# A change to a kernel

A Trainium2 kernel in raw Bass. Each change is traced through the code before it is run; then its result is given, and at the end why.

## The inputs

From the reference program:

~~~python
D_MODEL = 1024
BATCH = 1
SEQ = 256
DEPTH = 2
HEAD_DIM = 64
ATTN_Q_HEADS = 8
ATTN_KV_HEADS = 2
ATTN_GROUP = ATTN_Q_HEADS // ATTN_KV_HEADS
ATTN_WIDTH = ATTN_Q_HEADS * HEAD_DIM
ATTN_KV_WIDTH = ATTN_KV_HEADS * HEAD_DIM
WINDOW = 128
ATTN_BLOCK = 128
RWKV_HEADS = 8
RWKV_WIDTH = RWKV_HEADS * HEAD_DIM
DECAY_LORA = 64
ICLR_LORA = 64
GATE_LORA = 128
RWKV_SIZES = (RWKV_WIDTH, RWKV_WIDTH, RWKV_WIDTH, DECAY_LORA, ICLR_LORA, GATE_LORA)
RWKV_COLS = sum(RWKV_SIZES)
RWKV_LN_EPS = 64e-5
RET_HEADS = 8
RET_WIDTH = RET_HEADS * HEAD_DIM
RET_CHUNK = 128
ROPE_BASE = 10000.0
N_BRANCH = 3
IN_SIZES = (ATTN_WIDTH, ATTN_KV_WIDTH, ATTN_KV_WIDTH, RWKV_COLS,
            RET_WIDTH, RET_WIDTH, RET_WIDTH, RET_WIDTH, N_BRANCH * D_MODEL)
IN_WIDTH = sum(IN_SIZES)
D_FF = -((-8 * D_MODEL) // (3 * 256)) * 256
NORM_EPS = 1e-6
DEPTH_2 = 1
MIX_WIDTH = D_MODEL
MLSTM_WIDTH = MIX_WIDTH // 2
MLSTM_HEADS = 4
MLSTM_HEAD_DIM = MLSTM_WIDTH // MLSTM_HEADS
MLSTM_CHUNK = 128
def setup_inputs(seed=0):
    out = dict(first_inputs(seed))
    for name, value in second_inputs(seed + 1).items():
        if name != "x":
            out[name + "_2"] = value
    return out
def setup_inputs(seed=0):
    import zlib
    import numpy as np
    out = dict(_drawn_inputs(seed))
    spreads = {}
    factors = {'attn_q_norm_g': 8.0,
     'attn_k_norm_g': 8.0,
     'attn_sinks': 29.424,
     'rwkv_w2': 8.0,
     'rwkv_k_k': 7.343,
     'rwkv_k_a': 4.51,
     'rwkv_lnx_g': 4.644,
     'rwkv_lnx_b': 4.991,
     'b_ada_2': 2.696,
     'g_mix_2': 5.49,
     'conv_qk_b_2': 34.292,
     'mlstm_norm_g_2': 8.0,
     'conv_hy_b_2': 3.012,
     'hy_freq_2': 5.851,
     'hyena_norm_g_2': 8.0,
     'g_ffn_2': 5.645,
     'g_final_2': 8.007}
    for name, (base, spread) in spreads.items():
        noise = np.random.default_rng([zlib.crc32(name.encode()), seed]).standard_normal(out[name].shape)
        drawn = base * np.exp(spread * noise) if base else spread * noise
        out[name] = jnp.asarray(drawn.astype(out[name].dtype))
    for name, factor in factors.items():
        out[name] = (out[name] * factor).astype(out[name].dtype)
    return out
~~~

## The kernel

This version passes the check below. Parts that the changes do not touch are left out, as marked.

~~~python
import math
from contextlib import ExitStack
import numpy as np
import concourse.bass as bass
import concourse.mybir as mybir
from concourse.alu_op_type import AluOpType as ALU
F32 = mybir.dt.float32
U32 = mybir.dt.uint32
F32R = mybir.dt.float32r
ACT = mybir.ActivationFunctionType
AX = mybir.AxisListType.X
P = 128
T = 256
TT = T // P
D = 1024
KD = D // P
LAYERS = 2
HD = 64
HEADS = 8
# ... lines 20 to 29 left out
B_AK, B_AV, B_R, B_K, B_V, B_LORA, B_GD, B_AQ, B_RQ, B_RK, B_RV, B_RG, B_GATE = (
    0, 1, 2, 6, 10, 14, 15, 16, 20, 24, 28, 32, 36)
RW_BLOCKS = 14
H2, DH2 = 4, 128
EXPERTS, CAP, F_E = 16, 32, 2048
IN2 = 3600
RING, SLOT = 3, 4096
# ... lines 37 to 39 left out
LAYER_SLOTS, TWO_SLOTS, EXPERT_SLOTS = 45, 12, 12
# ... lines 41 to 66 left out
BASE_LEVEL, LEVELS = 5, 7
BLOCK = 1 << BASE_LEVEL
# ... lines 69 to 71 left out
C_ID, C_ONES, C_BD, C_PERM, C_DUP, C_COS, C_SIN = 0, 128, 256, 384, 512, 768, 1024
# ... lines 73 to 78 left out
C_N = C_HALF + 2
# ... lines 80 to 82 left out
D_CS, D_CI, D_MASK, D_Z, D_SEL, D_IOTA, D_TOK, D_NT = 0, 1024, 2048, 3072, 3328, 3840, 4096, 4098
D_WORK, D_N = 3840, 4100
# ... lines 85 to 92 left out
def layer_constants():
# ... lines 94 to 98 left out
    half = HD // 2
# ... lines 100 to 158 left out
def pack_second(a):
    rows = lambda v: np.concatenate([v, np.zeros((P - v.shape[0],) + v.shape[1:], v.dtype)], axis=0)
    b = a["b_in_2"][0]
    bias = np.concatenate([b[:2048], b[2064:]])
# ... lines 163 to 168 left out
def build(nc, io):
    ctx = ExitStack()
    with ctx:
# ... lines 172 to 181 left out
        xT = sb("xT", [P, KD, T])
        hT = sb("hT", [P, KD, T])
        con = sb("con", [P, C_N])
# ... lines 185 to 189 left out
        tri = sb("tri", [P, 2 * TT * HEADS * P])
# ... lines 191 to 195 left out
        bias = sb("bias", [P, 4])
        PS = ctx.enter_context(nc.psum_tensor("PS", [P, 8, 512], F32))
        def w_(at, *dims):
            n = 1
            for d in dims:
                n *= d
            v = work[:, at:at + n]
            if len(dims) == 2:
                v = v.rearrange("p (a b) -> p a b", b=dims[1])
            if len(dims) == 3:
                v = v.rearrange("p (a b c) -> p a b c", b=dims[1], c=dims[2])
            if len(dims) == 4:
                v = v.rearrange("p (a b c d) -> p a b c d", b=dims[1], c=dims[2], d=dims[3])
            return v
        def banks(at, n, *dims):
            v = PS[:, at:at + n, :].rearrange("p a b -> p (a b)")
            if dims:
                m = 1
                for d in dims:
                    m *= d
                v = v[:, 0:m]
            if len(dims) == 2:
                v = v.rearrange("p (a b) -> p a b", b=dims[1])
            if len(dims) == 3:
                v = v.rearrange("p (a b c) -> p a b c", b=dims[1], c=dims[2])
            return v
        ident, ones, bd = con[:, C_ID:C_ID + P], con[:, C_ONES:C_ONES + P], con[:, C_BD:C_BD + P]
        perm = con[:, C_PERM:C_PERM + P]
        epsc, lnxc, onec = bias[:, 0:1], bias[:, 1:2], bias[:, 2:3]
# ... lines 225 to 232 left out
        GT, Y = w_(7168, HB, T), w_(8192, HB, T)
# ... lines 234 to 306 left out
        c2 = w_(12288, D_WORK)
        c3 = cond.rearrange("p k n -> p (k n)")[:, 0:D_N - D_WORK]
        p2 = w_(16384, P2_N)
        wrt = lora[:, 256:384].rearrange("p (k e) -> p k e", e=EXPERTS)
# ... lines 311 to 314 left out
        FILT, KF = w_(0, TT, 4, 512), w_(4096, TT, 2, 2, 512)
        HYW3, DELTA = w_(8192, 2048), w_(10240, 2048)
        YF = w_(10240, TT, 2, 512)
        TMP = w_(8192, 4, 512)
# ... lines 319 to 326 stand in the diff
        ACOL = small[:, 0:16].rearrange("p (d t h) -> p d t h", t=TT, h=H2)
        gs1, gs2 = small[:, 16:24], small[:, 24:32]
        QK2, HX2 = proj[:, 28:36, :], proj[:, 36:48, :]
        tok_high, tok_low = rounded("tok_high", "proj", 0, [TT, D]), rounded("tok_low", "proj", 49 * T, [TT, D])
        XS = proj[:, 8:24, :].rearrange("p e (k s) -> p e k s", s=CAP)
        XSE = proj[:, 24, :].rearrange("p (k s) -> p k s", s=CAP)
        PICK = rounded("pick", "proj", 25 * T, [TT, 512])
        GE = proj[:, 29, :]
        flat = lambda a: proj[:, a:a + 2, :].rearrange("p a b -> p (a b)")
        HSE, HE, HTE, YE = flat(32), flat(34), flat(36), flat(38)
        AFF = proj[0:EXPERTS, 40, :]
        DIAG = flat(42)
        LOG = proj[:, 44, 0:32].rearrange("p (t e) -> p t e", e=EXPERTS)
        VAL, IDXU, IDXF = proj[0:EXPERTS, 45, 0:32], proj[0:EXPERTS, 45, 32:64], proj[0:EXPERTS, 45, 64:96]
        REP = proj[0:EXPERTS, 46, :].rearrange("p (a r s) -> p a r s", r=4, s=CAP)
        IG = proj[:, 47, 0:32].rearrange("p (a e) -> p a e", e=EXPERTS)
        ST4 = proj[:, 47, 32:64]
        ZERO = proj[:, 48, 0:P]
        SQ2, STD2, RSTD2 = proj[:, 48:56, :], proj[:, 40, :], proj[:, 41, :]
        E2F = w_(0, 4, T)
        G_STAT = stat[:, 0:4 * TT]
        more_slots = w_(0, 4, SLOT)
        YE2 = flat(30)
        def expert_slot(m):
# ... lines 351 to 353 left out
            return tri[:, 0:SLOT] if at == RING else more_slots[:, at - RING - 1, :]
        def place_full(m):
            return place_sems[PLACES[m % RING_E]]
        def expert_full(pair, m):
            return PLACE_BASE[PLACES[m % RING_E]] + 32 * (PAIR * EXPERT_SLOTS // RING_E * pair + m // RING_E + 1)
        names2 = """two_loaded f_hid f_arg f_sin f_abs f_win f_h f_filt f_sum kf_ready kf_out
            sq2 ss2 std2 h2_ready act2 dve2 conv_ready conv_act gate_rows ln_rows rows_ready em_rows
            m_tr m_out m_s m_em m_emo m_arg m_exp m_w m_num m_h
            z_tr z_out u2_ready yf_ready yt_ready z_ready2 r_sq r_ss r_std r_rs r_wide cat_ready
            tok2 tok2_out tok2_low rt_logit rt_max rt_exp rt_prob rt_tr topk_done ix_ready ix_out diag_ready row_ready pick_ready xs_psum xs_out
            expert_slots xs_staged ge_ready hs_ready he_ready ht_ready ht_out ye_ready scattered
            moe_sum vec2 out_done place6 place7 h2_scaled z_conv""".split()
        again = list(L.values())
        S = {n: again[i - 1] if 0 < i <= len(again) else sem(n) for i, n in enumerate(names2)}
        (two_loaded, f_hid, f_arg, f_sin, f_abs, f_win, f_h, f_filt, f_sum, kf_ready, kf_out,
         sq2, ss2, std2, h2_ready, act2, dve2, conv_ready, conv_act, gate_rows, ln_rows, rows_ready, em_rows,
         m_tr, m_out, m_s, m_em, m_emo, m_arg, m_exp, m_w, m_num, m_h,
         z_tr, z_out, u2_ready, yf_ready, yt_ready, z_ready2, r_sq, r_ss, r_std, r_rs, r_wide, cat_ready,
         tok2, tok2_out, tok2_low, rt_logit, rt_max, rt_exp, rt_prob, rt_tr, topk_done, ix_ready, ix_out, diag_ready, row_ready, pick_ready, xs_psum, xs_out,
         expert_slots, xs_staged, ge_ready, hs_ready, he_ready, ht_ready, ht_out, ye_ready, scattered,
         moe_sum, vec2, out_done, place6, place7, h2_scaled, z_conv) = (S[n] for n in names2)
        BASE2 = START + LAYERS * LAYER_BLOCKS
        FULL2 = 32 * LAYERS * LAYER_SLOTS // RING
        place_sems = ring_full + [place6, place7]
        PLACE_BASE = [FULL2 + 32 * 5, FULL2 + 32 * 3, FULL2 + 32 * 4] + [0] * (RING_E - RING)
        def out_place(n):
            return (2, 2, 0, 0)[n]
        def out_full(n):
# ... lines 382 to 384 left out
        def second_sync(sp, load, by_rows):
            for n in range(TWO_SLOTS):
                if n < RING:
                    sp.wait_ge(block_done, BASE2 - (RING - 1 - n))
                elif n < 8:
                    sp.wait_ge(block_done, BASE2 + 2 * (n - RING + 1))
                else:
                    sp.wait_ge(block_done, BASE2 + 12 + 2 * ((n - 8) // 2))
# ... lines 393 to 396 left out
                else:
                    s, half = out_place(n - 8), n % 2
# ... lines 399 to 411 left out
            for m in range(PAIR * EXPERT_SLOTS):
                if m == 1:
                    sp.wait_ge(block_done, BASE2 + 16)
                elif m == 2:
                    sp.wait_ge(yt_ready, 4)
                elif m == 5:
                    sp.wait_ge(r_ss, 2)
                elif m == 6:
                    sp.wait_ge(block_done, BASE2 + 18)
                elif m == 7:
                    sp.wait_ge(block_done, BASE2 + 20)
                elif m >= RING_E:
                    sp.wait_ge(expert_slots, EXPERT_SLOTS + m - RING_E + 1)
                    sp.sem_inc(slot_freed, 1)
                expert_load(m // EXPERT_SLOTS, m % EXPERT_SLOTS, m)
            with sp.Fori(1, EXPERTS // PAIR - 1) as pair:
                for m in range(PAIR * EXPERT_SLOTS):
                    sp.wait_ge(expert_slots, PAIR * EXPERT_SLOTS * pair + EXPERT_SLOTS + m - RING_E + 1)
                    sp.sem_inc(slot_freed, 1)
                    expert_load(PAIR * pair + m // EXPERT_SLOTS, m % EXPERT_SLOTS, m)
            for m in range(PAIR * EXPERT_SLOTS):
                sp.wait_ge(expert_slots, EXPERT_SLOTS * (EXPERTS - PAIR) + EXPERT_SLOTS + m - RING_E + 1)
                sp.sem_inc(slot_freed, 1)
                e, n = EXPERTS - PAIR + m // EXPERT_SLOTS, m % EXPERT_SLOTS
                if e == EXPERTS - 1 and n >= 10:
                    expert_half(e, n - 10, m)
# ... lines 438 to 448 stand in the diff
            nt = nc.tensor
            def norm_sums(n, lo=0, hi=KD):
                for k in range(lo, hi):
                    if k % 2 == 0:
                        pe.wait_ge(sq2, 4 * (n - 1) + k // 2 + 1)
                    mm = nt.matmul(PS[:, 2, 0:T], ones, SQ2[:, k, :], start=(k == 0), stop=(k == KD - 1))
                if hi == KD:
                    mm.then_inc(ss2, 1)
            def four_columns(bank, src, signal):
                for b in range(4):
                    for t in range(TT):
                        c = TT * b + t
                        mm = nt.matmul(PS[:, bank, c:c + 1], src[:, b, P * t:P * (t + 1)], ones[:, 0:1], start=True, stop=True)
# ... lines 462 to 469 left out
            def product(q, weight, moving, kn, n_blocks=2, m=P, scaled=None):
                if q >= 2:
                    if q - 2 < 16:
                        pe.wait_ge(act2, q - 1)
                    else:
                        pe.wait_ge(dve2, q - 17)
                for b in range(n_blocks):
                    for k in range(kn):
                        if b == 0 and scaled is not None:
                            pe.wait_ge(h2_ready, scaled + k + 1)
                        mm = nt.matmul(PS[0:m, q % 2, T * b:T * (b + 1)], weight(b, k), moving(k), start=(k == 0), stop=(k == kn - 1))
                mm.then_inc(block_done, 1)
            def project(lo, hi, scaled=None):
                for q in range(lo, hi):
                    n, half = q // 2, q % 2
# ... lines 485 to 497 left out
            def filter_spectra(lo, hi):
                for i in range(lo, hi):
                    o, s, kt = i // 4, i // 2 % 2, i % 2
                    if i >= 4:
                        pe.wait_ge(kf_out, i - 3)
                    for t in range(TT):
                        mm = nt.matmul(PS[:, 4 + i % 4, :], CS[:, t, s, P * kt:P * (kt + 1)], FILT[:, t, 2 * o + s, :], start=(t == 0), stop=(t == 1))
                    mm.then_inc(kf_ready, 1)
# ... lines 506 to 521 left out
            def mlstm():
# ... lines 523 to 536 left out
                pe.wait_ge(conv_act, 1)
                pe.wait_ge(m_out, 3)
                for h in range(H2):
# ... lines 540 to 543 left out
                    nt.matmul(PS[:, 4, :], sel, EMR[0:H2, :, :].rearrange("p a b -> p (a b)"), start=True, stop=True).then_inc(m_em, 1)
# ... lines 545 to 558 left out
            def hyena():
                for o in range(2):
                    if o == 0:
                        pe.wait_ge(z_conv, 1)
# ... lines 563 to 571 left out
                    for kt in range(TT):
                        if kt == 1:
                            pe.wait_ge(cat_ready if o else m_h, 1 if o else H2)
# ... lines 575 to 590 left out
                    for half in range(2):
                        back(half, 2, 4)
                        back(half + 2, 2, 4).then_inc(yt_ready, 1)
# ... lines 594 to 597 left out
            def out():
# ... lines 599 to 603 left out
                def part(q, b, lo, hi):
                    for k in range(lo, hi):
                        mm = nt.matmul(PS[:, q % 2, T * b:T * (b + 1)], weight(q - 16, b, k), hT[:, k, :], start=(k == 0), stop=(k == KD - 1))
# ... lines 607 to 612 left out
                four_rows(2, 2)
                pe.wait_ge(cat_ready, 2)
                for q in (16, 17):
                    part(q, 0, 4, KD)
                    part(q, 1, 0, KD).then_inc(block_done, 1)
# ... lines 618 to 630 stand in the diff
                    for b in range(4):
                        mm = nt.transpose(PS[:, 4 + i, P * b:P * (b + 1)], hT[:, 4 * g + b, P * t:P * (t + 1)], ident)
                    mm.then_inc(tok2, 1)
                pe.wait_ge(rt_prob, 1)
                for t in range(TT):
# ... lines 636 to 648 stand in the diff
                    if k >= 4:
# ... lines 650 to 658 stand in the diff
                for kk in range(2):
                    k = 2 * (n % 4) + kk
                    for j in range(4):
                        mm = nt.matmul(PS[32 * j:32 * j + 32, 2 + n // 4, :], x(k),
                                       w[:, F_E * kk + 512 * j:F_E * kk + 512 * (j + 1)], start=(k == 0), stop=(k == KD - 1))
# ... lines 664 to 670 left out
            def down(pair, m, halves=(0, 1)):
                d, w = m % EXPERT_SLOTS - 8, expert_slot(m)
                pe.wait_ge(place_full(m), expert_full(pair, m))
# ... lines 674 to 678 left out
            def down_half(pair, m, dh):
                w = expert_slot(m)
                pe.wait_ge(place_full(m), expert_full(pair, m))
                for d in range(2, 4):
                    for c in range(4):
                        at = 512 * (4 * (d - 2) + c)
                        mm = nt.matmul(PS[32 * c:32 * c + 32, 5 - dh, :], HTE[:, P * c + 32 * d:P * c + 32 * (d + 1)],
                                       w[:, at:at + 512], start=False, stop=(d == 3))
                mm.then_inc(expert_slots, 1)
            def scatter(lo, hi):
                for b in range(lo, hi):
                    src = (YE, YE2)[b // 4]
                    mm = nt.matmul(PS[:, YB[b // 2], T * (b % 2):T * (b % 2 + 1)], src[:, P * (b % 4):P * (b % 4 + 1)], GE,
                                   start=False, stop=False, skip_group_check=True)
                mm.then_inc(scattered, 1)
            def rest(e, pair, par):
# ... lines 695 to 697 left out
                pe.wait_ge(ye_ready, 2 * e + 2)
                scatter(0, KD)
            staged = lambda k: XSE[:, k, :]
            def expert(e, pair, par):
                pe.wait_ge(xs_staged, e)
                for n in range(8):
                    hidden(staged, pair, EXPERT_SLOTS * par + n)
                rest(e, pair, par)
            def first_expert():
# ... lines 707 to 709 left out
                for n in range(4):
                    if n in (1, 2):
                        gather(2 * n + 2, 2 * n + 4)
                    pe.wait_ge(xs_out, 2 * n + 2)
# ... lines 714 to 723 stand in the diff
                pe.wait_ge(xs_staged, e)
                for n in range(8):
                    hidden(staged, pair, EXPERT_SLOTS + n)
                turned(e)
# ... lines 728 to 742 stand in the diff
                with pe.Fori(1, EXPERTS // PAIR - 1) as pair:
                    for par in range(PAIR):
                        expert(PAIR * pair + par, pair, par)
                expert(EXPERTS - 2, EXPERTS // PAIR - 1, 0)
                last_expert()
            norm_sums(1)
# ... lines 749 to 752 left out
            pe.sem_inc(expert_slots, EXPERT_SLOTS)
            norm_sums(2)
            route()
            experts()
        def second_scalar(act):
            na = nc.scalar
            def root(n):
                act.wait_ge(ss2, n)
                na.activation(STD2, PS[:, 2, 0:T], ACT.Sqrt, bias=epsc, scale=1.0 / D).then_inc(std2, 1)
            def shifted(n, shift):
                for k in range(KD):
                    act.wait_ge(h2_scaled, KD * (n - 1) + k + 1)
                    na.activation(hT[:, k, :], hT[:, k, :], ACT.Identity, bias=mod[:, shift + k:shift + k + 1]).then_inc(h2_ready, 1)
            def four_roots(n):
                act.wait_ge(r_ss, n)
                na.activation(G_STAT, PS[:, 2, 0:4 * TT], ACT.Sqrt, bias=epsc, scale=1.0 / P).then_inc(r_std, 1)
            act.wait_ge(par_loaded, 16 * LAYERS)
            act.wait_ge(lora_loaded, 16 * LAYERS)
            act.dma_start(c2, io["constants_2"][:, 0:D_WORK]).then_inc(two_loaded, 16)
            act.dma_start(c3, io["constants_2"][:, D_WORK:D_N]).then_inc(two_loaded, 16)
            act.dma_start(wrt, io["router"]).then_inc(two_loaded, 16)
# ... lines 774 to 777 left out
            def proj_out(lo, hi):
                for q in range(lo, hi):
                    act.wait_ge(block_done, BASE2 + q + 1)
                    at = IN2_BLOCKS[q // 2]
                    for b in range(2):
                        if at is None:
                            n = 2 * (q % 2) + b
                            ins = na.activation(G4[0:H2, n, :], PS[0:H2, q % 2, T * b:T * (b + 1)], ACT.Identity,
                                                bias=p2[0:H2, P2_BG + n:P2_BG + n + 1])
                        else:
                            n = at + 2 * (q % 2) + b
                            ins = na.activation(proj[:, n, :], PS[:, q % 2, T * b:T * (b + 1)], ACT.Sigmoid if at == 12 else ACT.Identity,
                                                bias=p2[:, P2_BIN + n:P2_BIN + n + 1])
                    ins.then_inc(act2, 1)
            def filter_windows(lo, hi):
                for i in range(lo, hi):
# ... lines 794 to 796 left out
                    na.activation(WIN[:, i % 2, :], DELTA[:, 512 * c:512 * (c + 1)], ACT.Exp, scale=c3[:, D_NT - D_WORK + t:D_NT - D_WORK + t + 1]).then_inc(f_win, 1)
            def filter_spectra(lo, hi):
                for i in range(lo, hi):
                    o, s, kt = i // 4, i // 2 % 2, i % 2
                    act.wait_ge(kf_ready, i + 1)
                    na.activation(KF[:, kt, o, s, :], PS[:, 4 + i % 4, :], ACT.Copy).then_inc(kf_out, 1)
            root(1)
            shifted(1, 0)
            for n in range(2):
                proj_out(n, n + 1)
                act.wait_ge(f_arg, n + 1)
                na.activation(ARG, ARG, ACT.Sin).then_inc(f_sin, 1)
            proj_out(2, 3)
            act.wait_ge(f_abs, 1)
# ... lines 811 to 825 stand in the diff
            proj_out(8, 9)
            act.wait_ge(m_tr, 2)
            na.activation(small[:, 0:16], PS[:, 5, 0:16], ACT.Copy).then_inc(m_out, 1)
            act.wait_ge(rows_ready, 2)
            na.activation(EMR[0:H2], EMR[0:H2], ACT.Exp, scale=-1.0).then_inc(em_rows, 1)
            for h in range(H2):
                act.wait_ge(m_em, h + 1)
                na.activation(EMS.rearrange("p a b -> p (a b)"), PS[:, 4, :], ACT.Copy).then_inc(m_emo, 1)
                act.wait_ge(m_arg, h + 1)
                na.activation(E2, E2, ACT.Exp).then_inc(m_exp, 1)
                proj_out(9 + 2 * h, min(11 + 2 * h, 16))
            for o in range(2):
                act.wait_ge(z_tr, o + 1)
                for t in range(TT):
                    na.activation(ZTOK[:, t, :], PS[:, 6 + t if o else (7, 0)[t], :], ACT.Copy).then_inc(z_out, 1)
                if o == 0:
                    act.wait_ge(m_h, H2)
                    na.activation(E2F, HS2, ACT.Square).then_inc(r_sq, 1)
                    four_roots(1)
# ... lines 845 to 856 stand in the diff
                act.wait_ge(xs_psum, k + 1)
                na.activation(XS[:, :, k, :], banks(4 + k % 4, 1, EXPERTS, CAP), ACT.Copy).then_inc(xs_out, 1)
            with act.Fori(0, EXPERTS) as e:
                act.wait_ge(expert_slots, EXPERT_SLOTS * e + EXPERT_SLOTS + 4)
                na.activation(HSE, PS[:, 2, :], ACT.Silu).then_inc(hs_ready, 1)
                act.wait_ge(ht_ready, e + 1)
# ... lines 863 to 868 stand in the diff
            count = [0]
            def link(ins):
                count[0] += 1
                ins.then_inc(vec2, 1)
                dve.wait_ge(vec2, count[0])
            def square(n):
                x = slice(2 * n, 2 * n + 2)
                nv.tensor_tensor(SQ2[:, x, :], xT[:, x, :], xT[:, x, :], ALU.mult).then_inc(sq2, 1)
# ... lines 877 to 879 left out
            def norm(n, gain):
                root(n)
                for k in range(KD):
                    nv.scalar_tensor_tensor(hT[:, k, :], xT[:, k, :], gain[:, k:k + 1], RSTD2, ALU.mult, ALU.mult).then_inc(h2_scaled, 1)
# ... lines 884 to 911 left out
            def conv(dst, src, w, b, lo, hi, blocks):
# ... lines 913 to 924 left out
                if src == 0:
                    ins.then_inc(conv_ready, 1)
                else:
                    link(ins)
            def mlstm():
                f = G4[0:H2, 1::2, :]
# ... lines 931 to 939 stand in the diff
                link(nv.scalar_tensor_tensor(lf, f, 0.0, lf, ALU.min, ALU.subtract))
                link(nv.tensor_tensor_scan(bb[:, 0, :], zer[:, 0, :], lf[:, 0, :], 0.0, ALU.add, ALU.add))
                link(nv.tensor_tensor_scan(bb[:, 1, ::-1], zer[:, 0, :], lf[:, 1, ::-1], 0.0, ALU.add, ALU.add))
                link(nv.tensor_tensor(aa, i_, bb, ALU.subtract))
# ... lines 944 to 951 left out
                for h in range(H2):
# ... lines 953 to 966 left out
                    if h == H2 - 1:
                        dve.sem_inc(z_conv, 1)
# ... lines 969 to 976 left out
                    nv.tensor_tensor(HS2[:, h, :], NUM[:, 0, :], NUM[:, 1, :], ALU.add).then_inc(m_h, 1)
# ... lines 978 to 989 left out
            def hyena():
                z = HX2[:, 8:12, :]
                dve.wait_ge(m_h, H2)
                for o in range(2):
# ... lines 994 to 1004 left out
                    for half in range(2):
                        dve.wait_ge(yt_ready, 2 * o + half + 1)
# ... lines 1007 to 1011 left out
                        nv.tensor_tensor(zh, zh, HX2[:, 4 * o + half:4 * o + 4:2, :], ALU.mult).then_inc(z_ready2, 1)
                        dve.wait_ge(z_ready2, 2 * o + half + 1)
# ... lines 1014 to 1017 left out
                    if o == 0:
                        dve.wait_ge(act2, 16)
                        group_norm(1, HS2, P2_MN, 0, proj[:, 12:16, :])
                group_roots(2)
                group_norm(2, z, P2_HN, 4, None)
            def residual(n, signal, gate, bank):
                for b in range(2):
                    k = 2 * n + b
                    ins = nv.scalar_tensor_tensor(xT[:, k, :], PS[:, bank, T * b:T * (b + 1)], mod[:, gate + k:gate + k + 1], xT[:, k, :],
                                                  ALU.mult, ALU.add)
                ins.then_inc(signal, 1)
            def low_tokens(lo, hi):
                for i in range(lo, hi):
                    t, c = i // 2, slice(512 * (i % 2), 512 * (i % 2) + 512)
                    dve.wait_ge(tok2_out, i + 1)
                    nv.tensor_tensor(tok_low[:, t, c], PS[:, 4 + i, :], tok_high[:, t, c].bitcast(F32), ALU.subtract).then_inc(tok2_low, 1)
# ... lines 1034 to 1072 stand in the diff
                    dve.wait_ge(expert_slots, EXPERT_SLOTS * e + 8)
                    nv.tensor_scalar(XSE.rearrange("p k s -> p (k s)"), XS[:, e, :, :].rearrange("p k s -> p (k s)"), 1.0, None, ALU.mult)\
                        .then_inc(xs_staged, 1)
                def gates(e):
                    dve.wait_ge(scattered, e + 1)
                    at = bass.ts(e, 1)
                    nv.tensor_scalar(GE, iota, IG[:, 0, at], IG[:, 1, at], ALU.is_equal, ALU.mult).then_inc(ge_ready, 1)
                    dve.wait_ge(expert_slots, EXPERT_SLOTS * e + EXPERT_SLOTS + 8)
                    dve.wait_ge(hs_ready, e + 1)
                    nv.tensor_tensor(HE, HSE, PS[:, 3, :], ALU.mult).then_inc(he_ready, 1)
                def middle(e):
                    gates(e)
                    dve.wait_ge(expert_slots, EXPERT_SLOTS * e + 2 * EXPERT_SLOTS)
                    nv.tensor_copy(YE, PS[:, 5, :]).then_inc(ye_ready, 1)
                    nv.tensor_copy(YE2, PS[:, 4, :]).then_inc(ye_ready, 1)
# ... lines 1088 to 1090 left out
                with dve.Fori(1, EXPERTS - 1) as e:
                    stage(e)
                    middle(e)
                last = EXPERTS - 1
                stage(last)
                gates(last)
                dve.wait_ge(expert_slots, EXPERT_SLOTS * last + 2 * EXPERT_SLOTS - 1)
                nv.tensor_copy(YE, PS[:, 5, :]).then_inc(ye_ready, 1)
# ... lines 1099 to 1106 stand in the diff
            link(nv.scalar_tensor_tensor(gs1, mod[:, 8:16], 1.0, p2[:, P2_GMIX:P2_GMIX + KD], ALU.add, ALU.mult))
            link(nv.scalar_tensor_tensor(gs2, mod[:, 32:40], 1.0, p2[:, P2_GFFN:P2_GFFN + KD], ALU.add, ALU.mult))
            norm(1, gs1)
            filters()
            mlstm()
            hyena()
            for n in range(4):
                dve.wait_ge(block_done, BASE2 + 16 + n + 1)
                residual(n, dve2, 16, (16 + n) % 2)
                dve.wait_ge(dve2, n + 1)
                square(n)
            norm(2, gs2)
            route()
            experts()
# ... lines 1121 to 1127 stand in the diff
        def _(sp):
            def load(slot, pieces, landed=None):
                for dst, src in pieces:
                    sp.dma_start(dst, src).then_inc(ring_full[slot] if landed is None else landed, 16)
            def by_rows(w, slot, cols, place=None, landed=None):
# ... lines 1133 to 1138 left out
            for l in range(LAYERS):
                for n in range(LAYER_SLOTS):
                    if n >= RING:
                        sp.wait_ge(block_done, START + LAYER_BLOCKS * l + SLOT_DONE[n - RING])
                    else:
                        sp.wait_ge(block_done, START + LAYER_BLOCKS * l - (RING - 1 - n))
                    sp.sem_inc(slot_freed, 1)
# ... lines 1146 to 1148 left out
                    elif n < N_PROJ // 2:
                        by_rows(io["w_in"][l][:, IN_ORDER[n]:IN_ORDER[n] + 512], s, 512)
                        if l + n == 0:
                            sp.dma_start(con[:, :], io["constants"]).then_inc(con_loaded, 16)
# ... lines 1153 to 1166 left out
        def _(pool):
            pool.memset(bias[:, 0:1], EPS).then_inc(bias_set, 1)
            pool.memset(bias[:, 1:2], LNX_EPS).then_inc(bias_set, 1)
            pool.memset(bias[:, 2:3], 1.0).then_inc(bias_set, 1)
            for l in range(LAYERS):
# ... lines 1172 to 1178 left out
                pool.memset(w_(9216, 3072), 0.0).then_inc(gm_zero, 1)
# ... lines 1180 to 1191 left out
        def _(pe):
# ... lines 1193 to 1277 left out
            def norm_sums(m, lo, hi):
                for k in range(lo, hi):
                    if k % 2 == 0:
                        pe.wait_ge(sq_ready, 4 * m + k // 2 + 1)
                    mm = nt.matmul(PS[:, 2, 0:T], ones, SQ[:, k, :], start=(k == 0), stop=(k == KD - 1))
                if hi == KD:
                    mm.then_inc(ss_ready, 1)
            def project(l, lo, hi):
                for q in range(lo, hi):
                    s, half = q // 2 % RING, q % 2
# ... lines 1288 to 1388 left out
            def rwkv_levels(l):
# ... lines 1390 to 1392 left out
                for lev in range(BASE_LEVEL, LEVELS):
                    last = lev == LEVELS - 1
# ... lines 1395 to 1544 left out
            def mix(l, br, lo, hi):
                src, at, ready = ((proj, B_AQ, oa_out), (Y, 0, ob_ready), (proj, B_RQ, oc_ready))[br]
# ... lines 1547 to 1635 left out
        def _(act):
            na = nc.scalar
            def proj_out(l, lo, hi):
                for q in range(lo, hi):
                    act.wait_ge(block_done, done(l, q))
                    f = ACT.Copy
                    if 2 * q >= B_GATE:
                        f = ACT.Sigmoid
                    elif 2 * q >= B_RG:
                        f = ACT.Silu
                    na.activation(proj[:, 2 * q:2 * q + 2, :].rearrange("p a b -> p (a b)"), PS[:, bank(l, q), :], f).then_inc(act_taken, 1)
            def high_weights(l, *slots):
                for n in slots:
# ... lines 1649 to 1654 left out
                    na.activation(high(n)[:, w], ring[:, n % RING, w], ACT.Copy).then_inc(high_ready, 1)
            def norm_root(m):
                act.wait_ge(ss_ready, m + 1)
                na.activation(STD, PS[:, 2, 0:T], ACT.Sqrt, bias=epsc, scale=1.0 / D).then_inc(std_ready, 1)
# ... lines 1659 to 1662 left out
            def lora_outputs():
                for n, (dst, col) in enumerate(((X1, PL_W0), (AT, PL_A0))):
                    act.wait_ge(lora_done, n + 1)
                    for b in range(HB):
                        na.activation(dst[:, b, :], PS[:, 2 + 2 * n + b // 2, T * (b % 2):T * (b % 2 + 1)], ACT.Sigmoid,
                                      bias=par[:, col + b:col + b + 1]).then_inc(lora_out, 1)
                act.wait_ge(lora_done, 3)
                for n in range(2):
                    na.activation(GT[:, 2 * n:2 * n + 2, :].rearrange("p a b -> p (a b)"), PS[:, 6 + n, :], ACT.Copy).then_inc(lora_out, 1)
            def rwkv_prep():
                act.wait_ge(kk_ss, 1)
                na.activation(KK_STAT, PS[:, 2, 0:4 * HB], ACT.Sqrt).then_inc(kk_std, 1)
                act.wait_ge(tok_ready, 1)
                for t in range(TT):
                    na.activation(VTOK[:, t, :], PS[:, 4 + t, :], ACT.Copy).then_inc(tok_out, 1)
            def rwkv_exponentials():
                act.wait_ge(cum_ready, 2)
                na.activation(X1[:, :, :], X1[:, :, :], ACT.Exp, scale=-KAPPA).then_inc(exps_ready, 1)
                na.activation(X3[:, :, :], X2[:, :, :], ACT.Exp, scale=-KAPPA).then_inc(exps_ready, 1)
                act.wait_ge(exps_ready, 2)
                na.activation(X2[:, :, :], X2[:, :, :], ACT.Exp, scale=KAPPA).then_inc(exps_ready, 1)
                na.activation(MIDE, MID[:, :, 1], ACT.Exp, scale=-KAPPA).then_inc(exps_ready, 1)
            def rwkv_decayed():
                act.wait_ge(tok_ready, 2)
                for n in range(2):
                    na.activation(BKT[:, n, :], PS[:, 6 + n, :], ACT.Copy).then_inc(tok_out, 1)
            def rwkv_blocks_transposed(t):
                act.wait_ge(tq_ready, t + 1)
                for n in range(2):
                    g = 2 * t + n
                    na.activation(Q0[:, 4 * g:4 * g + 4, :].rearrange("p a b -> p (a b)"), PS[:, 6 + n, :], ACT.Copy).then_inc(q0_ready, 1)
            def rwkv_chunk(t):
                act.wait_ge(rhs_ready, t + 1)
                if t == 0:
                    act.dma_start(tri[:, 0:HEADS * 3 * P], io["decay"]).then_inc(dec_loaded, 16)
                for odd in range(2):
                    na.activation(RHS[:, odd::2, :], banks(6 + odd, 1, HB, HD), ACT.Copy).then_inc(rhs_out, 1)
                act.wait_ge(u_ready, t + 1)
                na.activation(U[:, :, :].rearrange("p a b -> p (a b)"), PS[:, 2, :], ACT.Copy).then_inc(u_out, 1)
                act.wait_ge(y_ready, t + 1)
                na.activation(Y[:, :, P * t:P * (t + 1)], banks(3, 1, HB, P), ACT.Copy).then_inc(y_out, 1)
            def rwkv_norm():
                act.wait_ge(vr_ready, 1)
                for t in range(TT):
                    na.activation(VRET[:, t, :], PS[:, t, :], ACT.Copy).then_inc(vr_out, 1)
# ... lines 1708 to 1806 left out
        def _(dve):
            nv = nc.vector
            count = [0]
            def link(ins):
                count[0] += 1
                ins.then_inc(vec_order, 1)
                dve.wait_ge(vec_order, count[0])
# ... lines 1814 to 1826 left out
            def square(n):
                x = slice(2 * n, 2 * n + 2)
                nv.tensor_tensor(SQ[:, x, :], xT[:, x, :], xT[:, x, :], ALU.mult).then_inc(sq_ready, 1)
# ... lines 1830 to 1913 left out
            def diagonal_blocks():
                dve.wait_ge(l_taken, GROUPS)
                for n in range(P // BLOCK):
                    c = slice(BLOCK * n, BLOCK * (n + 1))
                    src = LM[c, :, c].rearrange("p u c -> p c u").unsqueeze(2).broadcast_to([BLOCK, BLOCK, 2, TT * HEADS])
# ... lines 1919 to 2235 left out
~~~

## The check

Each version is built for the chip and then run in the instruction-level simulator with its race detector on. The run must end, and the outputs must be finite and agree with the reference within bounds. A version can fail by a data race, a semaphore race, a deadlock, NaN or inf, wrong values, a read of memory that it has not written, or a refusal by the build. The simulator fills memory that was never written with NaN and refuses most reads of bytes that still belong to an earlier tile. The race detector takes semaphore waits and drains, with what follows from them, as order. Queue order serves between TensorE's matmuls and transposes, except in the row-tile case below; on another engine it does not order a compute instruction's write after an earlier compute instruction's read, whatever the distance. It also counts as data races, when nothing orders them, two engines on one PSUM bank and 32-partition quadrant, reads included; two matmuls from different row tiles of one tiling mode into one bank and quadrant; and two Pool instructions in which different Q7 cores both read or both write the same 16 partitions, the cores being counted from each operand's start partition. A wait on an engine's compute instruction covers its earlier compute instructions. Most reads of SBUF or PSUM bytes last written under another tensor's name are refused, padding included.

## Change 1, to the kernel above

~~~diff
--- before.py
+++ after.py
@@ -319,8 +319,10 @@
         WIN = proj[:, 56:60, :].rearrange("p a b -> p (a b)").rearrange("p (a b) -> p a b", b=512)
         ZTOK = WIN
         YT_BANK = [6, 0, 7, 1]
+        OUT_ENDS = [3, 5, 7]
         E2, EMS, NUM = w_(0, 2, TT, T), w_(1024, 2, T), w_(1536, 2, T)
-        HS2, LF, BB = w_(2048, H2, T), w_(3072, 2, T), w_(3584, 2, T)
+        HS2 = w_(2048, H2, T)
+        LF, BB = (tri[:, n * 512:(n + 1) * 512].rearrange("p (a b) -> p a b", b=T) for n in range(2))
         VT2 = proj[:, 48:52, :].rearrange("p a b -> p (a b)").rearrange("p (a b) -> p a b", b=512)
         G4 = proj[:, 52:56, :]
         AA, NM, EMR, ZER = (proj[:, b:b + 2, :] for b in (0, 2, 4, 6))
@@ -438,11 +440,11 @@
                 else:
                     expert_load(e, n, m)
             y = io["yT"].rearrange("(k p) t -> p k t", p=P)
-            for half in range(2):
-                k = slice(4 * half, 4 * half + 4)
-                sp.wait_ge(h2_ready, 2 * KD + 1 + half)
+            for n, last in enumerate(OUT_ENDS):
+                k = slice(OUT_ENDS[n - 1] + 1 if n else 0, last + 1)
+                sp.wait_ge(h2_ready, 2 * KD + 1 + n)
                 sp.dma_start(y[:, k, :], hT[:, k, :]).then_inc(out_done, 16)
-            sp.wait_ge(out_done, 32)
+            sp.wait_ge(out_done, 16 * len(OUT_ENDS))
         def second_pool(pool):
             pool.wait_ge(layer_go, LAYERS)
         def second_tensor(pe):
@@ -618,13 +620,16 @@
                 for n in (2, 3):
                     loaded(n)
                     product(16 + n, lambda b, k: weight(n, b, k), lambda k: hT[:, k, :], KD)
+            YB = [6, 7, 0, 1]
+            def zero_banks(chosen):
+                for b in chosen:
+                    mm = nt.matmul(PS[:, b, :], ZERO, con[:, 0:512], start=True, stop=False, skip_group_check=True)
+                return mm
             def route():
-                for t in range(TT):
-                    for k in range(KD):
-                        if t == 0:
-                            pe.wait_ge(h2_ready, KD + k + 1)
-                        mm = nt.matmul(PS[:, 2, EXPERTS * t:EXPERTS * (t + 1)], hT[:, k, P * t:P * (t + 1)], wrt[:, k, :],
-                                       start=(k == 0), stop=(k == KD - 1))
+                for k in range(KD):
+                    pe.wait_ge(h2_ready, KD + k + 1)
+                    for t in range(TT):
+                        mm = nt.matmul(PS[:, 2 + t, 0:EXPERTS], hT[:, k, P * t:P * (t + 1)], wrt[:, k, :], start=(k == 0), stop=(k == KD - 1))
                 mm.then_inc(rt_logit, 1)
                 for i in range(4):
                     t, g = i // 2, i % 2
@@ -636,13 +641,15 @@
                     mm = nt.transpose(PS[0:EXPERTS, 3, P * t:P * (t + 1)], LOG[:, t, :], ident)
                 mm.then_inc(rt_tr, 1)
                 pe.wait_ge(topk_done, 1)
+                pe.wait_ge(dve2, 4)
+                zero_banks(YB[2:4])
+                pe.wait_ge(diag_ready, 1)
+                nt.matmul(PS[:, 3, :], ones[0:EXPERTS, :], DIAG[0:EXPERTS, :], start=True, stop=True).then_inc(row_ready, 1)
+                pe.wait_ge(topk_done, 2)
                 for a in range(2):
                     mm = nt.matmul(PS[:, 2, EXPERTS * a:EXPERTS * (a + 1)], REP[:, a, :, :].rearrange("p a b -> p (a b)"),
                                    ident[0:EXPERTS, 0:EXPERTS], start=True, stop=True)
                 mm.then_inc(ix_ready, 1)
-                pe.wait_ge(diag_ready, 1)
-                nt.matmul(PS[:, 3, :], ones[0:EXPERTS, :], DIAG[0:EXPERTS, :], start=True, stop=True).then_inc(row_ready, 1)
-                pe.wait_ge(pick_ready, 1)
                 pe.wait_ge(tok2_low, 4)
             def gather(lo, hi):
                 for k in range(lo, hi):
@@ -650,9 +657,10 @@
                         pe.wait_ge(xs_out, k - 3)
                     for n in range(2 * TT):
                         part, t = (tok_high, tok_low)[n % 2], n // 2
+                        if k == 0 and n % 2 == 0:
+                            pe.wait_ge(pick_ready, t + 1)
                         mm = nt.matmul(PS[:, 4 + k % 4, :], part[:, t, P * k:P * (k + 1)], PICK[:, t, :], start=(n == 0), stop=(n == 2 * TT - 1))
                     mm.then_inc(xs_psum, 1)
-            YB = [6, 7, 0, 1]
             def hidden(x, pair, m):
                 n, w = m % EXPERT_SLOTS, expert_slot(m)
                 pe.wait_ge(place_full(m), expert_full(pair, m))
@@ -714,10 +722,7 @@
                     hidden(first, 0, n)
                 for n in range(4, 8):
                     hidden(first, 0, n)
-                pe.wait_ge(dve2, 4)
-                for b in YB:
-                    mm = nt.matmul(PS[:, b, :], ZERO, con[:, 0:512], start=True, stop=False, skip_group_check=True)
-                mm.then_inc(scattered, 1)
+                zero_banks(YB[0:2]).then_inc(scattered, 1)
                 rest(0, 0, 0)
             def last_expert():
                 e, pair = EXPERTS - 1, EXPERTS // PAIR - 1
@@ -728,15 +733,14 @@
                 for n in (8, 9):
                     down(pair, EXPERT_SLOTS + n)
                 down_half(pair, EXPERT_SLOTS + 10, 0)
+                down_half(pair, EXPERT_SLOTS + 11, 1)
                 pe.wait_ge(ye_ready, 2 * e + 1)
                 scatter(0, 2)
                 scatter(2, 4)
-                down_half(pair, EXPERT_SLOTS + 11, 1)
-                norm_sums(3, 0, 4)
                 pe.wait_ge(ye_ready, 2 * e + 2)
                 scatter(4, 6)
                 scatter(6, 8)
-                norm_sums(3, 4, KD)
+                norm_sums(3)
             def experts():
                 first_expert()
                 expert(1, 0, 1)
@@ -811,15 +815,15 @@
             for n in range(4):
                 filter_windows(2 * n, 2 * n + 2)
                 proj_out(3 + n, 4 + n)
-            filter_spectra(0, 4)
-            proj_out(7, 8)
-            filter_spectra(4, 8)
-            act.wait_ge(conv_ready, 1)
-            na.activation(QK2, QK2, ACT.Silu).then_inc(conv_act, 1)
             act.wait_ge(gate_rows, 1)
             na.activation(LF[0:H2], LF[0:H2], ACT.Exp, scale=-1.0).then_inc(ln_rows, 1)
             act.wait_ge(ln_rows, 1)
             na.activation(LF[0:H2], LF[0:H2], ACT.Ln, bias=onec[0:H2, :]).then_inc(ln_rows, 1)
+            filter_spectra(0, 4)
+            act.wait_ge(conv_ready, 1)
+            na.activation(QK2, QK2, ACT.Silu).then_inc(conv_act, 1)
+            proj_out(7, 8)
+            filter_spectra(4, 8)
             act.wait_ge(m_tr, 1)
             for t in range(TT):
                 na.activation(VT2[:, t, :], PS[:, 6 + t, :], ACT.Copy).then_inc(m_out, 1)
@@ -845,12 +849,13 @@
             four_roots(2)
             root(2)
             shifted(2, 24)
+            na.activation(bias[:, 3:4], onec, ACT.Exp)
+            act.wait_ge(rt_max, 1)
+            na.activation(LOG, LOG, ACT.Exp).then_inc(rt_exp, 1)
             for i in range(4):
                 t, g = i // 2, i % 2
                 act.wait_ge(tok2, i + 1)
                 na.activation(tok_high[:, t, 512 * g:512 * (g + 1)], PS[:, 4 + i, :], ACT.Copy).then_inc(tok2_out, 1)
-            act.wait_ge(rt_max, 1)
-            na.activation(LOG, LOG, ACT.Exp).then_inc(rt_exp, 1)
             act.wait_ge(ix_ready, 1)
             na.activation(IG.rearrange("p a b -> p (a b)"), PS[:, 2, 0:32], ACT.Copy).then_inc(ix_out, 1)
             for k in range(KD):
@@ -863,6 +868,11 @@
                 na.activation(HTE, PS[:, 4, :], ACT.Copy).then_inc(ht_out, 1)
             act.wait_ge(expert_slots, EXPERT_SLOTS * (EXPERTS + 1))
             na.activation(YE2, PS[:, 4, :], ACT.Copy).then_inc(ye_ready, 1)
+            na.activation(bias[:, 3:4], onec, ACT.Sqrt)
+            for n in range(4):
+                x = slice(2 * n, 2 * n + 2)
+                act.wait_ge(moe_sum, n + 1)
+                na.activation(SQ2[:, x, :], xT[:, x, :], ACT.Square).then_inc(sq2, 1)
             root(3)
         def second_vector(dve):
             nv = nc.vector
@@ -931,9 +941,8 @@
                 i_ = G4[0:H2, 0::2, :]
                 lf, bb, aa, nm, emr, zer = (a[0:H2] for a in (LF, BB, AA, NM, EMR, ZER))
                 dve.wait_ge(act2, 6)
+                nv.scalar_tensor_tensor(lf, f, -1.0, f, ALU.mult, ALU.max).then_inc(gate_rows, 1)
                 conv(QK2, 0, P2_CQW, P2_CQB, 0, 8, 8)
-                dve.wait_ge(kf_ready, 8)
-                nv.scalar_tensor_tensor(lf, f, -1.0, f, ALU.mult, ALU.max).then_inc(gate_rows, 1)
                 dve.wait_ge(conv_ready, 1)
                 link(nv.memset(zer, 0.0))
                 dve.wait_ge(ln_rows, 2)
@@ -1034,39 +1043,43 @@
             def route():
                 m, s = ST4[:, 0:TT], ST4[:, TT:2 * TT]
                 wide = lambda a: a.unsqueeze(2).broadcast_to([P, TT, EXPERTS])
+                nv.memset(ZERO, 0.0)
                 dve.wait_ge(rt_logit, 1)
-                lg = banks(2, 1, TT, EXPERTS)
+                lg = PS[:, 2:4, 0:EXPERTS]
                 link(nv.tensor_reduce(m, lg, AX, ALU.max))
                 nv.tensor_tensor(LOG, lg, wide(m), ALU.subtract).then_inc(rt_max, 1)
-                low_tokens(0, 2)
                 dve.wait_ge(rt_exp, 1)
                 link(nv.tensor_reduce(s, LOG, AX, ALU.add))
                 link(nv.reciprocal(s, s))
                 nv.tensor_tensor(LOG, LOG, wide(s), ALU.mult).then_inc(rt_prob, 1)
-                low_tokens(2, 4)
+                low_tokens(0, 1)
                 dve.wait_ge(rt_tr, 1)
                 link(nv.tensor_copy(AFF, PS[0:EXPERTS, 3, 0:T]))
-                for g in range(CAP // 8):
+                groups = CAP // 8
+                for g in range(groups):
                     v, ix = VAL[:, 8 * g:8 * g + 8], IDXU[:, 8 * g:8 * g + 8].bitcast(U32)
                     link(nv.max(v, AFF))
-                    link(nv.max_index(ix, v, AFF))
-                    link(nv.match_replace(AFF, v, AFF, -1.0))
+                    ins = nv.max_index(ix, v, AFF)
+                    if g < groups - 1:
+                        link(ins)
+                        ins = nv.match_replace(AFF, v, AFF, -1.0)
+                    if g == groups - 2:
+                        ins.then_inc(topk_done, 1)
+                        dve.wait_ge(topk_done, 1)
+                    else:
+                        link(ins)
                 link(nv.tensor_copy(IDXF, IDXU.bitcast(U32)))
-                for a, src in enumerate((IDXF, VAL)):
-                    ins = nv.tensor_copy(REP[:, a, :, :], src.unsqueeze(1).broadcast_to([EXPERTS, 4, CAP]))
-                    if a == 0:
-                        link(ins)
-                ins.then_inc(topk_done, 1)
                 eye = ident[0:EXPERTS, 0:EXPERTS].unsqueeze(2).broadcast_to([EXPERTS, EXPERTS, CAP])
                 nv.tensor_tensor(DIAG[0:EXPERTS, :].rearrange("p (e s) -> p e s", s=CAP), eye,
                                  IDXF.unsqueeze(1).broadcast_to([EXPERTS, EXPERTS, CAP]), ALU.mult).then_inc(diag_ready, 1)
+                for a, src in enumerate((IDXF, VAL)):
+                    ins = nv.tensor_copy(REP[:, a, :, :], src.unsqueeze(1).broadcast_to([EXPERTS, 4, CAP]))
+                ins.then_inc(topk_done, 1)
+                low_tokens(1, 4)
                 dve.wait_ge(row_ready, 1)
-                nv.memset(ZERO, 0.0)
                 for t in range(TT):
-                    ins = nv.tensor_scalar(PICK[:, t, :], PS[:, 3, :], c3[:, D_TOK - D_WORK + t:D_TOK - D_WORK + t + 1], None, ALU.is_equal)
-                    if t == 0:
-                        link(ins)
-                ins.then_inc(pick_ready, 1)
+                    nv.tensor_scalar(PICK[:, t, :], PS[:, 3, :], c3[:, D_TOK - D_WORK + t:D_TOK - D_WORK + t + 1], None, ALU.is_equal)\
+                        .then_inc(pick_ready, 1)
             def experts():
                 iota = c3[:, 0:T]
                 def stage(e):
@@ -1099,8 +1112,6 @@
                 for n, b in enumerate((6, 7, 0, 1)):
                     dve.wait_ge(scattered, EXPERTS + n + 1)
                     residual(n, moe_sum, 40, b)
-                    dve.wait_ge(moe_sum, n + 1)
-                    square(n)
             for n in range(4):
                 square(n)
             dve.wait_ge(two_loaded, 16)
@@ -1121,7 +1132,7 @@
             root(3)
             for k in range(KD):
                 ins = nv.scalar_tensor_tensor(hT[:, k, :], xT[:, k, :], p2[:, P2_GFIN + k:P2_GFIN + k + 1], RSTD2, ALU.mult, ALU.mult)
-                if k % 4 == 3:
+                if k in OUT_ENDS:
                     ins.then_inc(h2_ready, 1)
         block = ctx.enter_context(nc.Block())
         @block.sync
~~~

### Trace

1. Hunks in order.
- LF and BB leave `work` columns 3072-4095 for `tri` columns 0-1023. OUT_ENDS is added.
- Sync stores y in three pieces and waits for `out_done` 48.
- PE route: logits go to banks 2 and 3, `zero_banks` appears, and the order of `topk_done`, `diag_ready` and `pick_ready` changes. Gather waits per t. Banks 0 and 1 are zeroed in route, 6 and 7 in `first_expert`.
- PE `last_expert`: both `down_half` calls precede the scatters, and `norm_sums(3)` comes last.
- Scalar: the LF Exp/Ln is moved earlier, as is the QK2 Silu. Two dummy activations write `bias[:, 3:4]`, LOG's Exp moves ahead of tok_high, and the last squares run on Scalar.
- Vector: `gate_rows` is earlier without the `kf_ready` wait. Route is reordered, the squares after the last residuals are removed, and `h2_ready` increments at OUT_ENDS.

2. LF/BB in `tri`: who else writes those bytes? The tri slot is an expert place, and expert load m = 0 has no wait of its own. PLACES is not printed. Sync has by then waited for BASE2+14, so product q = 13 is done. That product needs `act2` >= 12, hence the Scalar call of h = 1, which follows `m_arg` 2. The printed LF/BB uses come before the head loop, so `m_arg` covers them. Later BB readers in the left-out lines cannot be checked.

3. Removed `kf_ready` 8: LF no longer lies in FILT (`work` 0-4095), but E2, EMS, NUM and HS2 still do. Scalar reaches EMS only after `filter_spectra(4, 8)`, which itself waits for `kf_ready`. Vector's E2 argument needs ACOL, whose copies raise `m_out` after those spectra. The exact wait in the head loop is left out; nothing printed contradicts this order.

4. Does the early read of `f` have its data? QK2 is eight blocks, or four products, and the gate rows are another pair, so six products. `act2` 6 fits. It also fits the old order.

5. Could Scalar's early wait on `gate_rows` or `conv_ready` block? Vector gives both after `act2` 6, which Scalar has already raised to 7. PE product q = 9 needs `act2` 8, but spectra 0-3 already had to precede it, since the old Scalar order drained them first. No cycle shows.

6. Output: n = 0 takes k 0-3 at `h2_ready` 17, n = 1 takes 4-5 at 18, n = 2 takes 6-7 at 19. Vector increments at k = 3, 5, 7. Three DMAs give 48. Closed by `16 * len(OUT_ENDS)`.

7. Logits: interleaved groups for t = 0 and t = 1 are in separate banks 2 and 3, so one `start` does not clear the other's bits. `lg = PS[:, 2:4, 0:EXPERTS]` is [128, 2, 16] and matches LOG. The transpose into bank 3 waits for `rt_prob`, later than Vector's reads.

8. ZERO is `proj[:, 48, 0:P]`, inside SQ2. Was PE finished reading SQ2 for norm 2? Vector's norm 2 needed RSTD2 from `std2`, and Scalar raises that after `ss2` 2. PE reads ZERO after `topk_done` 1, which follows the memset on Vector. Banks 0 and 1 were last read by the residuals, and `pe.wait_ge(dve2, 4)` covers them. Banks 6 and 7 are zeroed after gather's copies are out through `xs_out`.

9. Top-k: with groups = 4, g = 2 raises `topk_done` to 1 after its `match_replace`, and g = 3 ends at `max_index`, linked. REP's last copy raises it to 2, and the bank 2 matmul waits for 2. The bank 3 row matmul waits for `diag_ready`, after AFF's read. Gather waits for `pick_ready` 1 before tokens of t = 0 and 2 before t = 1, and `tok2_low` 4 protects banks 4-7.

10. Dummy activations: column 3 is within `bias` [P, 4], and `onec` was set by Pool. The second dummy comes after Scalar has waited through chains that depend on its earlier `rt_exp`, so the two writes are ordered. No printed reader uses that column.

11. Final squares: `sq2` stands at 8 after two norms, and Scalar raises 9 to 12 after `moe_sum` 1 to 4. PE waits for 4*2 + k//2 + 1 = 9, 10, 11, 12. The producers are ordered by `moe_sum`, and SQ2's former readers by `scattered`.

12. `last_expert`, e = 15. Before the final copies `ye_ready` is 30. Vector runs `dve.wait_ge(expert_slots, EXPERT_SLOTS * last + 2 * EXPERT_SLOTS - 1)`, that is 203, then copies YE from bank 5 and adds 1. Scalar runs `act.wait_ge(expert_slots, EXPERT_SLOTS * (EXPERTS + 1))`, that is 204, then copies YE2 from bank 4 and adds 1. PE waits `ye_ready` 31 before `scatter(0, 2)` and 32 before `scatter(4, 6)`.

13. Who can bring `ye_ready` to 31? In the old order slot 11's `down_half` stood after the wait for 31. Thus 204, and with it Scalar's increment, could come only after Vector's. Now `down_half(pair, EXPERT_SLOTS + 11, 1)` raises 204 before PE waits. Is there another order? Vector needs 203 and Scalar needs 204, but neither waits for the other's copy. After its last HTE copy Scalar waits on `expert_slots` alone, and the engines are independent. Scalar's increment can therefore be the one that makes 31.

14. In that case `scatter(0, 2)`, with `src = (YE, YE2)[0]`, reads YE while Vector may still be writing it. So there is also an unordered read of YE under the same fault. A Vector copy that usually starts a slot earlier gives likely timing, not an order. Banks 4 and 5 do not conflict.

15. Weighing: steps 2 to 11 close or rest on left-out lines without a contradiction. Step 13 is structural: the wait for 31 can be met by either of two unordered increments. The semaphore race is the root, and the YE data race is its consequence. The forecast is a semaphore race on `ye_ready` in the last expert, with a data race report as the alternative.

Verdict before the run: it fails with a semaphore race (chance of passing: 6 in 100).

### Result

The version failed with a semaphore race.

~~~text
SemaphoreRace: Activation (I-10613) increments semaphore 196:rs_ready from 31 to 32 and is not ordered after PE (I-9834)'s wait for it >= 31, which can be met by DVE (I-12701) (incremented it to 31) and also by this update: on hardware the wait may pass after either.
~~~

## Trying a fix

Step 13 found this fault. The Activation update from 31 to 32 is the YE2 copy's, DVE's update to 31 is the YE copy's, and PE's wait is the one before `scatter(0, 2)`. The repair must order Scalar's increment after Vector's; one wait does so and keeps the early `down_half`.

~~~diff
--- before.py
+++ after.py
@@ -868,4 +868,5 @@
                 na.activation(HTE, PS[:, 4, :], ACT.Copy).then_inc(ht_out, 1)
             act.wait_ge(expert_slots, EXPERT_SLOTS * (EXPERTS + 1))
+            act.wait_ge(ye_ready, 2 * EXPERTS - 1)
             na.activation(YE2, PS[:, 4, :], ACT.Copy).then_inc(ye_ready, 1)
             na.activation(bias[:, 3:4], onec, ACT.Sqrt)
~~~

Scalar now adds to `ye_ready` only after Vector's increment to 31, the one PE's wait counts, so PE cannot pass on Scalar's and YE is complete. Vector's copy needs only `expert_slots` 203, which PE raises before its own waits, so no cycle appears. The total stays 32. What remains is a second fault the race hid, most likely LF and BB in `tri` against left-out lines, or the reordered route. Chance of passing: 86 in 100.

The patched version passed the check.

The run confirms that the added wait ends the semaphore race; the patched version was not run on a chip. It cures the fault, but with more order than the data need: the YE2 copy reads bank 4 and writes other bytes than the YE copy, yet it now waits for it. The overlap of the two copies is given up; the early `down_half` stays. The repair did not have to order Scalar's increment after Vector's: ordering it after PE's wait for 31, as the old place of slot 11's `down_half` did, or counting Scalar's copy on a semaphore of its own that PE also waits for, would end the race as well. No run tested the other hunks alone.

## Why change 1 failed

The deciding rule: an increment that a `>=` wait did not count is safe if it is ordered after the wait or after the increments that the wait counted. Before the change the wait itself held back slot 11's `down_half`, and with it Scalar's copy.

The Trainium skill's big-picture page says engines run in parallel and synchronise only through semaphores. A chip could thus run `scatter(0, 2)` on a YE still being written and give a wrong y (not run).

The trace in hindsight. The forecast was right. Step 13 decided it, and the message bears it out. Step 14's unordered read of YE was real in the failing version and is absent from the patched version, where Scalar can add to `ye_ready` only after Vector has made 31. Steps 2 and 3 rested partly on left-out lines (PLACES, later BB readers, the head loop's wait). The patched version keeps those moves unchanged, so the check raises no objection to them, nor to the rest of change 1.

To carry over. When a producer's signal is moved ahead of a consumer's wait, check whether another engine's increment of the same semaphore was held back only by that wait. An intermediate count that the increment of either of two unordered engines can meet does not say which one has finished.
